# A change to a kernel

A Trainium2 kernel in raw Bass. Each change is traced through the code before it is run; then its result is given, and at the end why.

## The inputs

From the reference program:

~~~python
D_MODEL = 1024
BATCH = 1
SEQ = 512
DEPTH = 2
DEC_BATCH = 1
DEC_SEQ = 64
PAST_LEN = 128
CHUNK = 64
N_PAR_LAYERS = (DEPTH + 1) // 2
N_GM_LAYERS = DEPTH // 2
POOL_WINDOWS = (2, 4, 8, 16)
POOL_GROUPS = 4
POOL_GROUP_DIM = D_MODEL // 8
POOL_WIDTH = POOL_GROUPS * POOL_GROUP_DIM
POOL_STATE = max(POOL_WINDOWS) - 1
N_HEADS = 8
HEAD_DIM = D_MODEL // 16
N_KV_HEADS = 4
Q_PER_KV = N_HEADS // N_KV_HEADS
ATT_WIDTH = N_HEADS * HEAD_DIM
N_IDX_HEADS = 8
IDX_DIM = 64
TOPK_MAX = 256
Q_BLOCK = 128
ROPE_THETA = 500000.0
MIX_WIDTH = POOL_WIDTH + ATT_WIDTH
GM_CHUNK = 128
GM_HALF = D_MODEL
GM_GROUPS = 8
GM_GROUP_DIM = GM_HALF // GM_GROUPS
N_EXPERT_GROUPS = 4
EXPERTS_PER_GROUP = 8
N_EXPERTS = N_EXPERT_GROUPS * EXPERTS_PER_GROUP
TOPK_IN_GROUP = 2
D_EXPERT = D_MODEL // 4
MOE_BLOCK = 128
RMS_EPS = 1e-6
LN_EPS = 1e-5
kernel_name = "hybrid_pool_dsa_gmlp_hmoe_stream_step"
~~~

The reference program's inputs, by name, type and shape:

~~~text
x_prompt: float32 [1, 512, 1024]
x_sample: float32 [1, 64, 1024]
cache_k: float32 [1, 1, 128, 4, 64]
cache_v: float32 [1, 1, 128, 4, 64]
cache_idx_k: float32 [1, 1, 128, 64]
state_pool: float32 [1, 1, 15, 512]
norm_mix: float32 [2, 1024]
norm_ffn: float32 [2, 1024]
norm_final: float32 [1024]
par_w_in: float32 [1, 1024, 2120]
par_pool_w: float32 [1, 4, 128, 128]
par_pool_scale: float32 [1, 512]
par_w_out: float32 [1, 1024, 1024]
gm_w_in: float32 [1, 1024, 2048]
gm_ln_g: float32 [1, 1024]
gm_ln_b: float32 [1, 1024]
gm_ws: float32 [1, 8, 128, 128]
gm_bs: float32 [1, 8, 128]
gm_w_out: float32 [1, 1024, 1024]
moe_router_group: float32 [2, 1024, 4]
moe_router_expert: float32 [2, 1024, 32]
moe_w_gate: float32 [2, 32, 1024, 256]
moe_w_up: float32 [2, 32, 1024, 256]
moe_w_down: float32 [2, 32, 256, 1024]
~~~

## The kernel

This version passes the check below. Parts that the changes do not touch are left out, as marked.

~~~python
from contextlib import ExitStack
import numpy as np
import concourse.bass as bass
from concourse import mybir
F32 = mybir.dt.float32
F32R = mybir.dt.float32r
BF16 = mybir.dt.bfloat16
I32 = mybir.dt.int32
U32 = mybir.dt.uint32
ALU = mybir.AluOpType
ACT = mybir.ActivationFunctionType
AX = mybir.AxisListType
P = 128
D = 1024
C = D // P
TP, TS = 512, 64
T = TP + TS
PAST = 128
ROWS = [P] * (TP // P) + [TS]
T0 = [P * j for j in range(len(ROWS))]
NT = len(ROWS)
# ... lines 22 to 39 left out
COLUMN = list(range(AFTER)) + [PAIRS] + list(range(AFTER, PAIRS))
# ... lines 41 to 92 left out
def build(nc, a, out):
    es = ExitStack()
    with es:
        sb = lambda name, shape, dt=F32: es.enter_context(nc.sbuf_tensor(name, shape, dt))
        sem = lambda name: es.enter_context(nc.semaphore(name))
        ps = [es.enter_context(nc.psum_tensor(f"bank{i}", [P, 512], F32)) for i in range(8)]
        dram = lambda name, shape, dt=F32: nc.dram_tensor(name, shape, dt, kind="Internal").ap()
        h_rows = [dram(f"h_rows{l}", [T, D]) for l in range(2)]
        y_rows = [dram(f"y_rows{l}", [2 * T, D]) for l in range(2)]
        x = sb("x", [P, NT, D])
# ... lines 103 to 107 left out
        mid = sb("mid", [P, 7168])
        dw_at = place()
        dw = sb("dw", [P, 2, C, 512])
        gain = sb("gain", [P, D])
# ... lines 112 to 115 left out
        st = sb("st", [P, 64])
        eps = sb("eps", [P, 3])
# ... lines 118 to 120 left out
        gates = sb("gates", [P, NT, 2])
# ... lines 122 to 130 left out
        at = [0]
        def cut(mem, n):
            v = mem[:, at[0]:at[0] + n]
            at[0] += n
            return v
        qiT = cut(ring, 4 * T).rearrange("p (a t) -> p a t", a=4)
        kiT = cut(ring, TP)
        kiTs = cut(ring, PAST + TS)
        kic = cut(ring, 64)
        kdi = cut(ring, 256).rearrange("p (b n) -> p b n", b=2)
        rl = cut(ring, 4096).rearrange("p (a n) -> p a n", a=8)
        kdc = rl[:, 6:8, :].rearrange("p a n -> p (a n)")[:, 0:640].rearrange("p (a n) -> p a n", a=5)
        assert at[0] <= 8192
        at[0] = 8192
        R = cut(ring, NT * QKV).rearrange("p (j n) -> p j n", j=NT)
        qT = cut(ring, 4 * T).rearrange("p (a t) -> p a t", a=4)
        kT = cut(ring, NKV * TP).rearrange("p (a t) -> p a t", a=NKV)
        kTs = cut(ring, NKV * (PAST + TS)).rearrange("p (a t) -> p a t", a=NKV)
        index = cut(ring, NT * TP).rearrange("p (j n) -> p j n", j=NT)
        vc = cut(ring, 256)
        assert at[0] <= 24576
        wgu = [ring[:, 12288 * b:12288 * b + 8192].rearrange("p (e w c n) -> p e w c n", e=2, w=2, c=C) for b in range(2)]
        wgu.append(dw[:, :, :, :].rearrange("p e c n -> p (e c n)").rearrange("p (e w c n) -> p e w c n", e=2, w=2, c=C))
        wdn = [ring[:, 12288 * b + 8192:12288 * b + 12288].rearrange("p (e c n) -> p e c n", e=2, c=2) for b in range(2)]
        wdn.append(hT[:, :, :].rearrange("p c t -> p (c t)")[:, 0:4096].rearrange("p (e c n) -> p e c n", e=2, c=2))
        ut = mid[:, 0:2 * T].rearrange("p (b n) -> p b n", b=2)
        um = mid[:, 2 * T:3 * T]
        lng, lnb = ring[:, 20480:21504], ring[:, 21504:22528]
        wsr = ring[:, 22528:23552].rearrange("p (g n) -> p g n", g=8)
# ... lines 160 to 165 stand in the diff
        kd = mid[:, 5120:6144].rearrange("p (b a n) -> p b a n", b=2, a=4)
        hTn = mid[:, 5120:6144].rearrange("p (c t) -> p c t", c=C)
        junk = mid[:, 6144:6656].bitcast(BF16)
        hT4 = mid[:, 6656:7168].rearrange("p (c t) -> p c t", c=C)
        ckr = mid[:, 2048:2304]
        dT = mid[:, 0:4 * T].rearrange("p (g t) -> p g t", g=NG)
        line = mid[:, 2304:2304 + NG * LINE].rearrange("p (g t) -> p g t", g=NG)
        ta, tb = mid[:, 4728:4728 + LINE], mid[:, 4728 + LINE:4728 + 2 * LINE]
        pool_out = [ta[:, 0:PW_], tb[:, 0:PW_]]
        heads_in = [[R[:, j, lo + P * g:lo + P * (g + 1)] for lo in (OQI, OQ) for g in range(4)] for j in range(NT)]
        rt = mid[:, 6144:6528].rearrange("p (a n) -> p a n", a=4)
        pw = mid[:, 6528:7040].rearrange("p (g n) -> p g n", g=NG)
        sp15 = sb("sp15", [HIST, 512])
        xg = hr
        xT = mid[:, 2048:4096].rearrange("p (b c n) -> p b c n", b=2, c=C)
        yb = mid[:, 4096:6144].rearrange("p (b n) -> p b n", b=2)
        sg, hh = mid[:, 6144:6400], mid[:, 6400:6656]
        hhT = mid[:, 6656:7168].rearrange("p (b c n) -> p b c n", b=2, c=2)
        cb = ring[:, 10240:20480].rearrange("p (j k n) -> p j k n", j=NT, k=2)
        v = mid[:, 2048:7168].rearrange("p (j n) -> p j n", j=NT)
        hTf = ring[:, 0:C * T].rearrange("p (c t) -> p c t", c=C)
        rounded = lambda name, shape, at: nc.alloc_sbuf_tensor_at(name, shape, F32R, offset=at)
        hTl = rounded("hT_low", [P, C, T], ring_at)
        hTh = rounded("hT_high", [P, C, T], hT_at)
        dwl = rounded("dw_low", [P, 2, C, 512], dw_at)
        high = [rounded(f"dw_high{i}", [P, C, 512], ring_at + 4 * lo) for i, lo in enumerate((4608, 8704))] * 3
        gTh = rounded("gated_high", [P, C, T], ring_at + 4 * 12800)
        gTl = rounded("gated_low", [P, C, T], ring_at + 4 * 17408)
        rq = mid[:, 2048:6144]
# ... lines 195 to 239 left out
        s_cache, s_gain, s_wr = sem("cache_loaded"), sem("gain_loaded"), sem("router_loaded")
# ... lines 241 to 243 left out
        s_ssq, s_h, s_tp, s_ht = sem("squares"), sem("rows_normed"), sem("rows_turned"), sem("hT_written")
        s_eps = sem("eps_set")
        s_gx, s_rt4, s_rc4 = sem("last_rows_by_gain"), sem("last_rows_turned"), sem("last_rows_copied")
# ... lines 247 to 250 left out
        s_res = sem("residual_added")
# ... lines 252 to 263 left out
        s_ge, s_gat = sem("gate_exp"), sem("gates")
# ... lines 265 to 270 left out
        s_lg3, s_lgc, s_root4, s_xt1 = (sem("logits_of_three_tiles"), sem("three_tiles_logits_copied"), sem("last_root"),
# ... lines 272 to 285 left out
        s_cl = [sem(f"y_loaded{j}") for j in range(NT)]
# ... lines 287 to 302 left out
        UNIT = {t: n for n, t in enumerate(t for t in tasks if t[0] not in ("turn", "index"))}
# ... lines 304 to 317 left out
        def _(sp):
# ... lines 319 to 334 left out
            def load_gain(n):
                src = [a["norm_mix"][0], a["norm_ffn"][0], a["norm_mix"][1], a["norm_ffn"][1], a["norm_final"]][n]
                if n:
                    sp.wait_ge(s_h, NT * n)
                sp.dma_start(gain[:, :], src.partition_broadcast(P)).then_inc(s_gain, 16)
# ... lines 340 to 344 left out
            def weights(w, l, e, dst, signal):
                sp.dma_start(dst, a[w][l, bass.ds(e, 1)].rearrange("e (p c) n -> p (e c) n", c=C)).then_inc(signal, 16)
# ... lines 347 to 350 left out
            def downs(l, es_, dst, signal):
                for k in range(2):
                    sp.dma_start(dst[:, k], a["moe_w_down"][l, bass.ds(es_[k], 1)]
                                 .rearrange("e (p c) n -> p (e c) n", c=2)).then_inc(signal, 16)
            def store_rows(n, l, tiles=range(NT)):
                for j in tiles:
                    sp.wait_ge(s_h, NT * n + j + 1)
                    sp.dma_start(h_rows[l][T0[j]:T0[j] + ROWS[j], :], row(n, j)[0:ROWS[j], :]).then_inc(s_hst[j % 2], 16)
            def experts(l):
# ... lines 360 to 369 left out
                sp.wait_ge(s_ord, l + 1)
                fill(3, 0, 1)
                for i in range(4, 8):
                    fill(i, i % 3, i - 2)
                with sp.Fori(4, AFTER // 2) as r:
                    fill(2 * r, 0, 2 * r - 1)
                    fill(2 * r + 1, 1, 2 * r)
                fill(AFTER, 0, AFTER - 1)
                for i in range(AFTER + 1, PAIRS):
                    fill(i, i % 2, i)
                if l == 0:
                    dense(7)
                sp.wait_ge(s_ovf, l + 1)
                npairs = sp.value_load(ovf[0:1, NOV + 1:NOV + 2], min_val=0, max_val=NOV // 2)
                with sp.If(npairs > 0):
                    with sp.Fori(0, npairs) as m:
                        sp.wait_ge(o_d[l], m + 1)
                        es_ = [sp.value_load(ovf[0:1, bass.ds(2 * m + k, 1)], min_val=0, max_val=NE - 1) for k in range(2)]
                        for k, e in enumerate(es_):
                            weights("moe_w_gate", l, e, wgu[0][:, k, 0], o_wga[l])
                        for k, e in enumerate(es_):
                            weights("moe_w_up", l, e, wgu[0][:, k, 1], o_wgu[l])
                        for k, e in enumerate(es_):
                            sp.dma_start(wdn[0][:, k], a["moe_w_down"][l, bass.ds(e, 1)]
                                         .rearrange("e (p c) n -> p (e c) n", c=2)).then_inc(o_wd[l], 16)
                with sp.Else():
                    pass
            def third_pair(l, k):
                sp.wait_ge(s_dwf, 6 * (l + 1) + 1 - k)
# ... lines 399 to 405 stand in the diff
            load_gain(0)
            sp.dma_start(con[:, :], a["con"]).then_inc(s_con, 16)
            sp.dma_start(x[:, 1, :], a["x_prompt"][0, P:2 * P, :]).then_inc(s_xl[1], 16)
            dense(0)
            for j in range(2, 4):
                sp.dma_start(x[:, j, :], a["x_prompt"][0, P * j:P * j + P, :]).then_inc(s_xl[j], 16)
            sp.dma_start(x[0:TS, 4, :], a["x_sample"][0]).then_inc(s_xl[4], 16)
            sp.dma_start(kic, a["cache_idx_k"][0, 0]).then_inc(s_cache, 16)
            sp.dma_start(ckr, a["cache_k"][0, 0].rearrange("s h d -> s (h d)")).then_inc(s_cache, 16)
            sp.dma_start(vc, a["cache_v"][0, 0].rearrange("s h d -> s (h d)")).then_inc(s_cache, 16)
            sp.dma_start(sp15[:, :], a["state_pool"][0, 0]).then_inc(s_cache, 16)
            dense(1)
            sp.dma_start(pscale[:, :], a["par_pool_scale"][0].rearrange("(g p) -> p g", p=P), allow_slow_non_contiguous=True).then_inc(s_small, 16)
            load_router(0)
            sp.wait_ge(s_ssq, NT)
            sp.dma_start(pw[:, :, :], a["par_pool_w"][0].rearrange("g c d -> c g d")).then_inc(s_pwl, 16)
            load_gain(1)
            for q in range(2, 5):
                dense(q)
            sp.wait_ge(s_pev, UNIT["state", 1] + 1)
            for k in range(2):
                sp.dma_start(out[5 + 4 * k][0, 0], pool_out[k][0:HIST, :]).then_inc(s_poo, 16)
            dense(5)
            sp.wait_ge(s_ia, 4 * NIH)
            gate_ups(0, (0, 1), 0)
            dense(6)
            downs(0, (4, 5), wdn[2], s_wd[2])
            sp.wait_ge(s_rope, 2 * NT)
            for o, lo, w in ((2, OK_, 256), (3, OV, 256), (4, OKI, 64)):
                dst = out[o][0, 0] if o == 4 else out[o][0, 0].rearrange("t h d -> t (h d)")
                sp.dma_start(dst.rearrange("(j p) n -> p j n", p=P), R[:, 0:4, lo:lo + w]).then_inc(s_kvo, 16)
                dst = out[o + 4][0, 0] if o == 4 else out[o + 4][0, 0].rearrange("t h d -> t (h d)")
                sp.dma_start(dst, R[0:TS, 4, lo:lo + w]).then_inc(s_kvo, 16)
# ... lines 439 to 454 left out
            combine(0)
            dense(8)
            for b in range(2):
                sp.dma_start(*((lng, a["gm_ln_g"][0].partition_broadcast(P)) if b else
                               (lnb, a["gm_ln_b"][0].partition_broadcast(P)))).then_inc(s_gml, 16)
            sp.dma_start(wsr, a["gm_ws"][0].rearrange("g t s -> t g s")).then_inc(s_gml, 16)
            load_router(1)
            load_gain(3)
            dense(9)
            sp.wait_ge(s_wst, 1)
            sp.dma_start(gbT, a["gm_bs"][0].partition_broadcast(P)).then_inc(s_gbt, 16)
            dense(10)
            sp.wait_ge(s_ln, NT)
            sp.dma_start(out[10][0, 0], v[0:TS, 4, :]).then_inc(s_gvo, 16)
            dense(11)
            dense(12)
            gate_ups(1, (0, 1), 0, (0,))
            downs(1, (4, 5), wdn[2], s_wd[2])
            third_pair(1, 1)
            gate_ups(1, (0, 1), 0, (1,))
            store_rows(3, 1, range(0, 3))
            sp.wait_ge(s_dwf, 13)
            downs(1, (0, 1), wdn[0], s_wd[0])
            store_rows(3, 1, range(3, 4))
            gate_ups(1, (2, 3), 1, (0,))
            store_rows(3, 1, range(4, NT))
            gate_ups(1, (2, 3), 1, (1,))
            for b in range(2):
                sp.wait_ge(s_xg[b], 16 * FILLED[b] + 16)
            third_pair(1, 0)
            downs(1, (2, 3), wdn[1], s_wd[1])
# ... lines 486 to 493 stand in the diff
            sp.wait_ge(s_hst[1], 16 * 6)
            sp.wait_ge(s_gvo, 16)
            sp.wait_ge(s_poo, 16 * 2)
        @block.gpsimd
        def _(pool):
            done = [0]
            def link(ins):
                done[0] += 1
                ins.then_inc(s_pc, 1)
                pool.wait_ge(s_pc, done[0])
            pool.memset(st[:, 18:46], 1.0).then_inc(s_eps, 1)
# ... lines 505 to 510 stand in the diff
            pool.wait_ge(s_pev, UNIT["pool", 7] + 1)
            pool.wait_ge(s_pz, 1)
            pool.wait_ge(s_te, 1)
            for g in range(NG):
                src, w = line[:, g, :], 1
                for i in range(g + 1):
                    dst = (ta, tb)[i % 2]
                    w *= 2
                    link(pool.tensor_tensor(dst[:, w - 1:LINE], src[:, w - 1:LINE], src[:, w - 1 - w // 2:LINE - w // 2], ALU.add))
                    src = dst
                dst = (ta, tb)[(g + 1) % 2]
                pool.tensor_tensor(dst[:, XP0:XP0 + 16], src[:, XP0:XP0 + 16], c_("rcnt", NG)[:, g, :], ALU.mult)
                link(pool.tensor_scalar(dst[:, XP0 + 16:LINE], src[:, XP0 + 16:LINE], 1.0 / w, None, ALU.mult))
                pool.tensor_tensor(dT[:, g, 0:TP], dst[:, XP0:XP0 + TP], line[:, g, XP0:XP0 + TP], ALU.subtract)
                link(pool.tensor_tensor(dT[:, g, TP:T], dst[:, XS0:LINE], line[:, g, XS0:LINE], ALU.subtract))
                pool.nop().then_inc(s_dt, 1)
            def carry(signal, to, before):
                pool.wait_ge(signal, before)
                pool.tensor_tensor(cell[:, to:to + 1], cell[:, 4:5], cell[:, 5:6], ALU.add).then_inc(signal, 1)
            def gather(l, n, b, signal):
                pool.indirect_dma_start(xg[:, b, :], None, h_rows[l], bass.IndirectOffsetOnAxis(ap=tab[:, n, 0:1], axis=0),
                                        bounds_check=T - 1, oob_is_err=False).then_inc(signal, 16)
            def scatter(l, i, b):
                pool.wait_ge(s_yea, i + 1 + STEPS * l)
                pool.wait_ge(s_yed, i + 1 + STEPS * l)
                pool.indirect_dma_start(y_rows[l], bass.IndirectOffsetOnAxis(ap=tab[:, COLUMN[i], 1:2], axis=0), yb[:, b, :], None,
                                        bounds_check=2 * T - 1, oob_is_err=False).then_inc(s_sc[b], 16)
            def weights_low(q):
                for k in range(2):
                    pool.wait_ge(s_hi, 2 * (q - 7) + k + 1)
                    part = dw[:, q % 2, 4 * k:4 * k + 4, :]
                    pool.tensor_tensor(dwl[:, q % 2, 4 * k:4 * k + 4, :], part, high[q - 7][:, 4 * k:4 * k + 4, :].bitcast(F32),
                                       ALU.subtract).then_inc(s_lo, 1)
            def hT_low(j, written, before):
                pool.wait_ge(written, before + j + 1)
                cols = slice(T0[j], T0[j] + ROWS[j])
                pool.tensor_tensor(hTl[:, :, cols], hTf[:, :, cols], hTh[:, :, cols].bitcast(F32), ALU.subtract).then_inc(s_hl, 1)
            for l in range(2):
# ... lines 549 to 568 left out
                    pool.tensor_tensor(cell[:, 2 * l + 1:2 * l + 2], cell[:, 4:5], cell[:, 5:6], ALU.add).then_inc(o_cry[l], 1)
                    pool.wait_ge(s_sc[1], 16 * FILLED[1] * (l + 1))
                    pool.nop().then_inc(o_fr[l], 1)
                    with pool.Fori(0, npairs) as m:
                        pool.wait_ge(o_t[l], m + 1)
                        carry(o_cry[l], 2 * l + 1, 7 * m + 1)
                        pool.tensor_copy(gix[:, :], tab[:, bass.ds(m + STEPS + 1, 1), :].rearrange("p a v -> p (a v)")).then_inc(o_cry[l], 1)
                        carry(o_cry[l], 2 * l + 1, 7 * m + 3)
                        pool.indirect_dma_start(xg[:, 1, :], None, h_rows[l], bass.IndirectOffsetOnAxis(ap=gix[:, 0:1], axis=0),
                                                bounds_check=T - 1, oob_is_err=False).then_inc(o_xg[l], 16)
                        pool.wait_ge(o_y[l], 2 * m + 2)
                        carry(o_cry[l], 2 * l + 1, 7 * m + 4)
                        pool.tensor_copy(six[:, :], tab[:, bass.ds(m + STEPS, 1), :].rearrange("p a v -> p (a v)")).then_inc(o_cry[l], 1)
                        carry(o_cry[l], 2 * l + 1, 7 * m + 6)
                        pool.indirect_dma_start(y_rows[l], bass.IndirectOffsetOnAxis(ap=six[:, 1:2], axis=0), yb[:, 1, :], None,
                                                bounds_check=2 * T - 1, oob_is_err=False).then_inc(o_sc[l], 16)
                        pool.wait_ge(o_sc[l], 16 * m + 16)
                        pool.wait_ge(o_xg[l], 16 * m + 32)
                        carry(o_cry[l], 2 * l + 1, 7 * m + 7)
                        pool.nop().then_inc(o_fr[l], 1)
                with pool.Else():
                    pass
                for b in range(2):
                    pool.wait_ge(s_sc[b], 16 * FILLED[b] * (l + 1))
                pool.wait_ge(o_xg[l], 16)
                pool.nop().then_inc(s_moe[l], 1)
                if l == 0:
                    for j in range(NT):
                        hT_low(j, s_ht, TURNS[2])
# ... lines 598 to 603 stand in the diff
                return act.activation(dst, src, ACT.Copy, scale=scale)
            def split(q):
                act.wait_ge(s_dw[q % 2], 16 * (q // 2 + 1))
                if q == 8:
                    act.wait_ge(s_res, 15)
                elif q > 8:
                    act.wait_ge(s_dwf, q - 1)
                for k in range(2):
                    copy(high[q - 7][:, 4 * k:4 * k + 4, :], dw[:, q % 2, 4 * k:4 * k + 4, :]).then_inc(s_hi, 1)
            def turned(j, dsts, low=None, at=None):
                low = 2 * (j % 2) if low is None else low
                at = T0[j] if at is None else at
                for dst in dsts:
                    for k in range(2):
                        ins = copy(dst[:, 4 * k:4 * k + 4, at:at + ROWS[j]],
                                   ps[low + k][:, :].rearrange("p (c t) -> p c t", c=4)[:, :, 0:ROWS[j]])
                return ins
            def square(n, j, before):
                if n == 0:
                    act.wait_ge(s_xl[j], 16)
                else:
                    act.wait_ge(s_res, before)
                act.activation(junk[0:ROWS[j], :], x[0:ROWS[j], j, :], ACT.Square, scale=D ** -0.5,
                               accum_out=st[0:ROWS[j], j:j + 1]).then_inc(s_ssq, 1)
                act.wait_ge(s_ssq, NT * n + j + 1)
                act.activation(st[0:ROWS[j], 5 + j:6 + j], st[0:ROWS[j], j:j + 1], ACT.Sqrt, bias=eps[0:ROWS[j], 0:1]).then_inc(s_rs, 1)
            def hT_copy(n, j, low=None):
                act.wait_ge(s_tp, TURNS[n] + j + 1)
                if n in (1, 3):
# ... lines 633 to 638 left out
            def last_copy(l, hf):
                act.wait_ge(s_rt4, 2 * l + hf + 1)
                copy(hT4[:, 4 * hf:4 * hf + 4, :], ps[hf][:, :].rearrange("p (c t) -> p c t", c=4)[:, :, 0:TS]).then_inc(s_rc4, 1)
            def last_rows(l):
                act.wait_ge(s_root4, l + 1)
                copy(row(2 * l + 1, 4)[0:TS, :], row(2 * l + 1, 4)[0:TS, :], st[0:TS, 18:19]).then_inc(s_h, 1)
            def norm(n):
                before = lambda j: [0, 10, 15, 25, 30][n] - NT + j + 1
                ahead = n % 2 == 0
                if ahead:
                    square(n, 0, before(0))
                for j in range(NT):
                    if n == 3 and j == NT - 1:
                        last_copy(1, 0)
                    if not ahead:
                        square(n, j, before(j))
                    elif j + 1 < NT:
                        square(n, j + 1, before(j + 1))
                        if n == 2 and j + 1 == NT - 1:
                            split(8)
                    if n == 3 and j == NT - 1:
                        last_copy(1, 1)
                        last_rows(1)
                    elif n < 4:
                        hT_copy(n, j)
            act.wait_ge(s_eps, 3)
            act.activation(eps[:, 2:3], eps[:, 0:1], ACT.Sqrt)
            norm(0)
            def proj_copy(q, j):
# ... lines 668 to 670 left out
                if ROWS[j] == P:
                    copy(R[:, j, order(q):order(q) + QC], acc[:, 0:QC]).then_inc(s_pev, 1)
                else:
                    h = QC // 2
                    copy(R[0:TS, j, order(q):order(q) + h], acc[0:TS, 0:h])
                    copy(R[0:TS, j, order(q) + h:order(q) + QC], acc[TS:P, 0:h]).then_inc(s_pev, 1)
            def heads_turned(j):
# ... lines 678 to 680 left out
                copy(qT[:, :, T0[j]:T0[j] + ROWS[j]], b0[:, :, 0:ROWS[j]], -SCALE)
                dst = kT[:, :, T0[j]:T0[j] + P] if j < 4 else kTs[:, :, PAST:PAST + TS]
                copy(dst, b1[:, :, 0:ROWS[j]]).then_inc(s_te, 1)
            for task in tasks:
                if task[0] == "proj":
                    proj_copy(task[1], task[2])
                elif task[0] == "pool":
# ... lines 688 to 691 left out
                    if m % 2 == 0:
                        copy(line[:, g, XP0:XP0 + HALF], acc[:, 0:HALF]).then_inc(s_pev, 1)
                    else:
                        copy(line[:, g, XP0 + HALF:XP0 + TP], acc[:, 0:TP - HALF])
                        copy(line[:, g, XS0:LINE], acc[:, TP - HALF:HALF]).then_inc(s_pev, 1)
                elif task[0] == "state":
# ... lines 698 to 700 left out
                    copy(pool_out[task[1]][0:HIST, :], unit_bank(n)[0:HIST, :]).then_inc(s_pev, 1)
                elif task[0] == "map":
# ... lines 703 to 706 left out
                    if g < NG:
                        copy(R[:, 0:4, OQI + P * g:OQI + P * (g + 1)], acc[:, :].rearrange("p (j t) -> p j t", j=4),
                             pscale[:, g:g + 1]).then_inc(s_pev, 1)
                    else:
                        for k in range(NG):
                            ins = copy(heads_in[4][k][:, 0:TS], acc[:, TS * k:TS * (k + 1)], pscale[:, k:k + 1])
                        ins.then_inc(s_pev, 1)
                elif task[0] == "turn":
# ... lines 715 to 721 left out
                    if i == 0:
                        copy(kiTs[:, 0:PAST], b0[:, 0, :])
                        copy(line[:, :, XS0 - HIST:XS0], ps[0][:, 128:192].rearrange("p (g n) -> p g n", g=4)[:, :, 0:HIST])
                        copy(kTs[:, :, 0:PAST], b1).then_inc(s_te, 1)
                    else:
                        j = i - 1
                        copy(qiT[:, :, T0[j]:T0[j] + ROWS[j]], b0[:, :, 0:ROWS[j]])
                        dst = kiT[:, T0[j]:T0[j] + P] if j < 4 else kiTs[:, PAST:PAST + TS]
                        copy(dst, b1[:, 0, 0:ROWS[j]]).then_inc(s_te, 1)
# ... lines 731 to 738 left out
            def exp(u):
# ... lines 740 to 742 left out
                act.activation(sm[0:r, u % 4, 0:n], sm[0:r, u % 4, 0:n], ACT.Exp, bias=st[0:r, 20 + u % 4:21 + u % 4],
                               scale=-1.0, accum_out=st[0:r, 10 + u % 4:11 + u % 4]).then_inc(s_ex, 1)
            def probsT(u):
# ... lines 746 to 751 left out
                src, dst = (z.rearrange("p (c n) -> p c n", c=4) for z in (ps[u % 2][:, :], pT[:, u % 2, :]))
                if b < 4:
                    copy(dst[:, 0:b + 1, :], src[:, 0:b + 1, :]).then_inc(s_pte, 1)
                else:
                    copy(dst[:, 0, 0:TS], src[:, 0, 0:TS])
                    copy(dst[0:TS, 1, 0:TS], src[0:TS, 1, 0:TS]).then_inc(s_pte, 1)
            def heads(g):
                b, k = g // NKV, g % NKV
                act.wait_ge(s_pv, 2 * g + 2)
                copy(heads_in[b][4 + k][:, 0:ROWS[b]], ps[4][:, 0:ROWS[b]]).then_inc(s_oe, 1)
            exp(0)
            exp(1)
            for g in range(NP2):
# ... lines 765 to 774 left out
                if g >= 8:
                    j = g // 4 - 2
                    if g % 4 == 0:
                        square(1, j, 2 * j + 2)
                    elif g % 4 == 2:
                        hT_copy(1, j, 0)
            act.activation(eps[:, 2:3], eps[:, 0:1], ACT.Sqrt)
            square(1, 3, 8)
            hT_copy(1, 3, 2)
            last_copy(0, 0)
            square(1, 4, 10)
            last_copy(0, 1)
            last_rows(0)
            def experts(l):
# ... lines 789 to 791 left out
                def turned(i, b, first=False, halves=2):
# ... lines 793 to 795 left out
                    for k in range(halves):
                        ins = copy(xT[:, b, 4 * k:4 * k + 4, :], ps[k][:, :].rearrange("p (c t) -> p c t", c=4))
                    ins.then_inc(s_xte, 1)
                def rest(i, b, g, first=False, last=False):
# ... lines 800 to 808 left out
                    copy(yb[:, b, 512:1024], ps[7][:, :]).then_inc(s_yea, 1)
# ... lines 810 to 819 left out
                with act.If(npairs > 0):
                    with act.Fori(0, npairs) as m:
                        act.wait_ge(o_t[l], m + 1)
                        for k in range(2):
                            ins = copy(xT[:, 1, 4 * k:4 * k + 4, :], ps[k][:, :].rearrange("p (c t) -> p c t", c=4))
# ... lines 825 to 829 left out
                        copy(yb[:, 1, 512:1024], ps[7][:, :]).then_inc(o_y[l], 1)
# ... lines 831 to 833 left out
            act.activation(eps[:, 2:3], eps[:, 0:1], ACT.Sqrt)
            split(7)
            norm(2)
            for n in range(2 * NT):
                j = n % NT
                if n == NT + 1:
                    split(9)
                act.wait_ge(s_gps, n + 1)
                act.activation(v[0:ROWS[j], j, (n // NT) * 512:(n // NT + 1) * 512], ps[4 + n % 4][0:ROWS[j], :],
                               ACT.Gelu_apprx_tanh).then_inc(s_gev, 1)
            def v_roots():
                act.wait_ge(s_va, NT)
                act.activation(st[:, 46:51], st[:, 37:46:2], ACT.Sqrt, bias=eps[:, 1:2]).then_inc(s_vr, 1)
            def u_gelu(n):
                act.wait_ge(s_gps, 2 * NT + n + 1)
                if n >= 2:
                    act.wait_ge(s_gtl, n - 1)
                for k in range(2):
                    ins = act.activation(ut[:, n % 2, k * HALF:(k + 1) * HALF], ps[u_bank(n) + k][:, 0:HALF], ACT.Gelu_apprx_tanh)
                ins.then_inc(s_gev, 1)
            def gated_high(n):
                act.wait_ge(s_gu, n + 1)
                copy(gTh[:, n, :], ut[:, n % 2, :]).then_inc(s_gth, 1)
            v_roots()
            u_gelu(0)
            for n in range(C):
                if n + 1 < C:
                    u_gelu(n + 1)
                gated_high(n)
                if n in (0, 4):
                    split(10 + n // 4)
            split(12)
# ... lines 866 to 873 stand in the diff
            def link(ins):
                done[0] += 1
                ins.then_inc(s_dc, 1)
                dve.wait_ge(s_dc, done[0])
            def inverse_root(r, square, root, e, dst):
                link(dve.reciprocal(dst, root))
                link(dve.scalar_tensor_tensor(st[0:r, 60:61], square, e, dst, ALU.add, ALU.mult))
                link(dve.tensor_scalar(st[0:r, 60:61], st[0:r, 60:61], dst, 3.0, ALU.mult, ALU.subtract))
                link(dve.scalar_tensor_tensor(dst, st[0:r, 60:61], -0.5, dst, ALU.mult, ALU.mult))
            def norm_tile(n, j):
                r = ROWS[j]
                dve.wait_ge(s_rs, NT * n + j + 1)
                inverse_root(r, st[0:r, j:j + 1], st[0:r, 5 + j:6 + j], 1e-6, st[0:r, 14 + j:15 + j])
                if n in (1, 3) and j == NT - 1:
                    dve.nop().then_inc(s_root4, 1)
                    return
                if j >= 2 and n < 4:
                    dve.wait_ge(s_tp, TURNS[n] + j - 1)
                if j >= 2 and n in (1, 3):
                    dve.wait_ge(s_hst[j % 2], 16 * ((3 - j % 2) * (n // 2) + j // 2))
                dve.scalar_tensor_tensor(row(n, j)[0:r, :], x[0:r, j, :], st[0:r, 14 + j:15 + j], gain[0:r, :],
                                         ALU.mult, ALU.mult).then_inc(s_h, 1)
            def last_by_gain(n, hf):
                cols = slice(hf * 512, hf * 512 + 512)
                if hf == 0:
                    dve.wait_ge(s_tp, TURNS[n] + 3)
                    dve.wait_ge(s_hst[0], 16 * (3 * (n // 2) + 2))
                dve.wait_ge(s_res, (9 + hf, 20 + 5 * hf)[n // 2])
                dve.tensor_tensor(row(n, 4)[0:TS, cols], x[0:TS, 4, cols], gain[0:TS, cols], ALU.mult).then_inc(s_gx, 1)
            def norm(n, first):
                first(0)
                dve.wait_ge(s_gain, 16 * (n + 1))
                for j in range(NT):
                    if j + 1 < NT:
                        first(j + 1)
                    norm_tile(n, j)
            def rope(j, lo, nh, dup, dst_n):
# ... lines 911 to 920 left out
                dve.tensor_tensor(x1, t[0], t[1], ALU.subtract)
# ... lines 922 to 928 left out
            norm(0, lambda j: None)
# ... lines 930 to 981 left out
            def masked(u):
# ... lines 983 to 991 left out
                dve.tensor_tensor_reduce(sm[0:r, u % 4, 0:n], ps[2 + u % 2][0:r, 0:n], index[0:r, b, 0:n], 1.0, 3.0e38,
                                         ALU.add, ALU.min, st[0:r, 20 + u % 4:21 + u % 4]).then_inc(s_sm, 1)
            def normed(u):
# ... lines 995 to 997 left out
                link(dve.reciprocal(st[0:r, 56 + u % 2:57 + u % 2], st[0:r, 10 + u % 4:11 + u % 4]))
                dve.tensor_scalar(sm[0:r, u % 4, 0:n], sm[0:r, u % 4, 0:n], st[0:r, 56 + u % 2:57 + u % 2], None,
                                  ALU.mult).then_inc(s_pr, 1)
            def tile_add(n):
# ... lines 1002 to 1006 left out
                if r == P:
                    dve.tensor_tensor(xs, xs, acc[0:r, :], ALU.add).then_inc(s_res, 1)
                else:
                    dve.tensor_tensor(xs[:, 0:256], xs[:, 0:256], acc[0:r, 0:256], ALU.add)
                    dve.tensor_tensor(xs[:, 256:512], xs[:, 256:512], acc[r:P, 0:256], ALU.add).then_inc(s_res, 1)
            def choose(lo, hi):
# ... lines 1013 to 1016 left out
                link(dve.tensor_tensor(lg4, lg4, mg[:, t, :].to_broadcast([P, n, NGRP]), ALU.subtract))
# ... lines 1018 to 1028 left out
                dve.tensor_tensor(gdf[:, t, 0:1], me[:, t, 1:2], me[:, t, 0:1], ALU.subtract)
# ... lines 1030 to 1043 left out
            for g in range(NP2):
# ... lines 1045 to 1051 left out
                elif g == 4:
                    dve.wait_ge(s_pev, NPRE)
                    dve.memset(ps[6][64:P, 144:180], 0.0).then_inc(s_lz, 1)
                    dve.wait_ge(s_gain, 32)
# ... lines 1056 to 1069 left out
            def dense_out(k):
                dve.wait_ge(s_gev, 2 * NT + C)
                dve.memset(ps[4][64:P, 144:180], 0.0).then_inc(s_lz, 1)
                dve.wait_ge(s_gain, 16 * (2 * k + 2))
                for n in range(2 * NT):
# ... lines 1075 to 1078 left out
                    dve.tensor_tensor(xs, xs, out_bank(n)[0:r, :], ALU.add).then_inc(s_res, 1)
# ... lines 1080 to 1086 left out
            def route(l):
# ... lines 1088 to 1090 left out
                link(dve.tensor_scalar(ls[:, 4, :], logit_bank[l][:, 144:180], st[:, 18:19], None, ALU.mult))
# ... lines 1092 to 1104 left out
                link(dve.tensor_tensor(dlt, exc, c_("base"), ALU.subtract))
# ... lines 1106 to 1134 left out
                link(dve.tensor_tensor(by_half(step_), by_half(c_("kept")), ret, ALU.subtract))
# ... lines 1136 to 1144 left out
                dve.scalar_tensor_tensor(gap, colp[:, KEPT // 2:KEPT // 2 + 1], had, now, ALU.mult, ALU.subtract)
                link(dve.scalar_tensor_tensor(moved, c_("iota")[:, 0:PAIRS], float(KEPT // 2), mine, ALU.is_equal, ALU.subtract))
                link(dve.scalar_tensor_tensor(colv, moved, gap, colp, ALU.mult, ALU.subtract))
# ... lines 1148 to 1163 left out
                link(dve.reciprocal(gates[:, :, 0:1], gdf[:, :, 0:1]))
                dve.tensor_tensor(gates[:, :, 1:2], gates[:, :, 0:1], gsm[:, :, 1:2], ALU.mult).then_inc(s_gat, 1)
# ... lines 1166 to 1201 left out
            def combine(l, j):
                r = ROWS[j]
                dve.wait_ge(s_cl[j], 16 * (l + 1))
                link(dve.scalar_tensor_tensor(x[0:r, j, :], cb[0:r, j, 0, :], gates[0:r, j, 0:1], x[0:r, j, :],
                                              ALU.mult, ALU.add))
                dve.scalar_tensor_tensor(x[0:r, j, :], cb[0:r, j, 1, :], gates[0:r, j, 1:2], x[0:r, j, :],
                                         ALU.mult, ALU.add).then_inc(s_res, 1)
            route(0)
            experts(0)
            for k in range(2):
                dve.wait_ge(s_hi, k + 1)
                part = dw[:, 1, 4 * k:4 * k + 4, :]
                dve.tensor_tensor(dwl[:, 1, 4 * k:4 * k + 4, :], part, high[0][:, 4 * k:4 * k + 4, :].bitcast(F32),
                                  ALU.subtract).then_inc(s_lo, 1)
            norm(2, lambda j: combine(0, j))
            for k in range(2):
                dve.wait_ge(s_hi, 3 + k)
                part = dw[:, 0, 4 * k:4 * k + 4, :]
                dve.tensor_tensor(dwl[:, 0, 4 * k:4 * k + 4, :], part, high[1][:, 4 * k:4 * k + 4, :].bitcast(F32),
                                  ALU.subtract).then_inc(s_lo, 1)
# ... lines 1222 to 1227 left out
            for j in range(NT):
                r = ROWS[j]
                dve.wait_ge(s_gev, NT + j + 1)
                for k in range(2):
                    ins = dve.bn_stats(st[0:r, 24 + 6 * k:30 + 6 * k], v[0:r, j, k * 512:k * 512 + 512])
                link(ins)
                dve.bn_aggr(st[0:r, 36 + 2 * j:38 + 2 * j], st[0:r, 24:36]).then_inc(s_va, 1)
                dve.wait_ge(s_va, j + 1)
                dve.scalar_tensor_tensor(v[0:r, j, :], v[0:r, j, :], st[0:r, 36 + 2 * j:37 + 2 * j], lng[0:r, :], ALU.subtract, ALU.mult).then_inc(s_vc, 1)
            dve.wait_ge(s_vc, NT)
            dve.wait_ge(s_vr, 1)
            var, inv, t5 = st[:, 37:46:2], st[:, 51:56], st[:, 56:61]
            link(dve.reciprocal(inv, st[:, 46:51]))
            link(dve.scalar_tensor_tensor(t5, var, 1e-5, inv, ALU.add, ALU.mult))
            link(dve.tensor_tensor(t5, t5, inv, ALU.mult))
            link(dve.tensor_scalar(t5, t5, -3.0, -0.5, ALU.add, ALU.mult))
            link(dve.tensor_tensor(inv, inv, t5, ALU.mult))
            for j in range(NT):
                r = ROWS[j]
                dve.scalar_tensor_tensor(v[0:r, j, :], v[0:r, j, :], st[0:r, 51 + j:52 + j], lnb[0:r, :], ALU.mult, ALU.add).then_inc(s_ln, 1)
            def gate(n):
                lo = 2 * (n % 2)
                dve.wait_ge(s_mx, n + 1)
                dve.wait_ge(s_gbt, 16)
                if n:
                    dve.wait_ge(s_gu, n)
                dve.tensor_tensor(um[:, 0:TP].rearrange("p (j t) -> p j t", j=4), ps[lo][:, :].rearrange("p (j t) -> p j t", j=4),
                                  gbT[:, n, :].unsqueeze(1).to_broadcast([P, 4, P]), ALU.add)
                dve.tensor_tensor(um[:, TP:T], ps[lo + 1][:, 0:TS], gbT[:, n, 0:TS], ALU.add).then_inc(s_mxe, 1)
                dve.wait_ge(s_mxe, n + 1)
                dve.wait_ge(s_gev, 2 * NT + n + 1)
                dve.tensor_tensor(ut[:, n % 2, :], ut[:, n % 2, :], um, ALU.mult).then_inc(s_gu, 1)
                dve.wait_ge(s_gth, n + 1)
                dve.tensor_tensor(gTl[:, n, :], ut[:, n % 2, :], gTh[:, n, :].bitcast(F32), ALU.subtract).then_inc(s_gtl, 1)
            for n in range(C):
                gate(n)
# ... lines 1264 to 1270 stand in the diff
                return pe.transpose(dst, src, ident[0:k, 0:k])
            def norm_turn(n, j, low=None):
                r = ROWS[j]
                pe.wait_ge(s_h, NT * n + j + 1)
                if low is None:
                    low = 2 * (j % 2)
                    if j >= 2:
                        pe.wait_ge(s_ht, TURNS[n] + j - 1)
                for c in range(C):
                    src = row(n, j)[0:r, c * P:(c + 1) * P] if n in (1, 3) else row(n, j)[0:r, c:D:C]
                    ins = turn(ps[low + c // 4][:, (c % 4) * P:(c % 4) * P + r], src, r)
                ins.then_inc(s_tp, 1)
            pe.wait_ge(s_con, 16)
            norm_turn(0, 0)
            norm_turn(0, 1)
            def split_product(acc, q, j, hi, lo, ready=None, between=None):
                cols = slice(T0[j], T0[j] + ROWS[j])
                for c in range(C):
                    if between is not None:
                        between(c)
                    if ready is not None:
                        pe.wait_ge(ready, c + 1)
                    for n, (left, right) in enumerate(((hi, high[q - 7]), (hi, dwl[:, q % 2]), (lo, high[q - 7]))):
                        ins = pe.matmul(acc, left[:, c, cols], right[:, c, :],
                                        start=(c == 0 and n == 0), stop=(c == C - 1 and n == 2))
                return ins
            def late_low_product(acc, q, j, hi, lo, between):
                cols = slice(T0[j], T0[j] + ROWS[j])
                pe.wait_ge(s_hth, j + 1)
                for c in range(C):
                    if c == C // 2:
                        between()
                    for n, right in enumerate((high[q - 7], dwl[:, q % 2])):
# ... lines 1304 to 1425 left out
            def last_turn(l, hf):
                pe.wait_ge(s_gx, 2 * l + hf + 1)
                if hf == 0:
                    pe.wait_ge(s_ht, TURNS[2 * l + 1] + 3)
                for c in range(4):
                    ins = turn(ps[hf][:, c * P:c * P + TS], row(2 * l + 1, 4)[0:TS, (4 * hf + c) * P:(4 * hf + c + 1) * P], TS)
# ... lines 1432 to 1460 left out
            def probs_turn(g):
# ... lines 1462 to 1468 left out
                for u in (2 * g, 2 * g + 1):
                    pe.wait_ge(s_pr, u + 1)
                    for c, (k, _) in enumerate(chunks(b)):
                        ins = turn(ps[u % 2][0:k, c * P:c * P + r], sm[0:r, u % 4, c * P:c * P + k], r)
                    ins.then_inc(s_ptp, 1)
            def values(g):
# ... lines 1475 to 1482 left out
                for c, (k, vals) in enumerate(ch):
# ... lines 1484 to 1488 left out
            def out_steps(n):
# ... lines 1490 to 1494 left out
                if n >= 2:
                    pe.wait_ge(s_res, n - 1)
# ... lines 1497 to 1533 left out
            def dense_out(k):
                for n in range(2 * NT):
# ... lines 1536 to 1541 left out
                    if n >= 3:
                        pe.wait_ge(s_res, 15 * k + n - 2)
# ... lines 1544 to 1579 left out
            def experts(l):
                def turn_rows(b):
                    for c in range(C):
                        ins = turn(ps[c // 4][:, (c % 4) * P:(c % 4 + 1) * P], xg[:, b, c:D:C], P)
# ... lines 1584 to 1689 left out
            def u_in(n):
# ... lines 1691 to 1694 left out
                for c in range(C):
                    for i, (w, rows) in enumerate(((high[q - 7], hTh), (dwl[:, q % 2], hTh), (high[q - 7], hTl))):
# ... lines 1697 to 1728 left out
_OUTS = [(1, TP, D), (1, TS, D), (1, 1, TP, NKV, HD), (1, 1, TP, NKV, HD), (1, 1, TP, HD), (1, 1, HIST, PW_),
         (1, 1, TS, NKV, HD), (1, 1, TS, NKV, HD), (1, 1, TS, HD), (1, 1, HIST, PW_), (1, 1, TS, D)]
def kernel(**inputs):
# ... lines 1732 to 1740 left out
    outs = [nc.dram_tensor(f"out_{i}", shape, F32, kind="ExternalOutput").ap() for i, shape in enumerate(_OUTS)]
# ... lines 1742 to 1744 left out
~~~

## The check

Each version is built for the chip and then run in the instruction-level simulator with its race detector on. The run must end, and the outputs must be finite and agree with the reference within bounds. A version can fail by a data race, a semaphore race, a deadlock, NaN or inf, wrong values, a read of memory that it has not written, or a refusal by the build. The simulator fills memory that was never written with NaN and refuses most reads of bytes that still belong to an earlier tile.

## Change 1, to the kernel above

~~~diff
--- before.py
+++ after.py
@@ -160,6 +160,7 @@
         gbT = wsr
         wsm = ring[:, 23552:24576].rearrange("p (g n) -> p g n", g=8)
         hr = mid[:, 0:2048].rearrange("p (b n) -> p b n", b=2)
+        LAST = [NT - 1] + list(range(NT - 1))
         row = lambda n, j: mid[:, j * D:(j + 1) * D] if n == 4 else hr[:, j % 2, :]
         sm = mid[:, 2048:4096].rearrange("p (a n) -> p a n", a=4)
         pT = mid[:, 4096:5120].rearrange("p (a n) -> p a n", a=2)
@@ -399,7 +400,7 @@
                 gate_ups(l, (4, 5), 2, (k,))
             def combine(l):
                 sp.wait_ge(s_moe[l], 1)
-                for j in range(NT):
+                for j in (LAST if l else range(NT)):
                     sp.dma_start(cb[0:ROWS[j], j], y_rows[l][2 * T0[j]:2 * (T0[j] + ROWS[j]), :]
                                  .rearrange("(p k) n -> p k n", k=2)).then_inc(s_cl[j], 16)
             sp.dma_start(x[:, 0, :], a["x_prompt"][0, 0:P, :]).then_inc(s_xl[0], 16)
@@ -486,8 +487,8 @@
             load_gain(4)
             experts(1)
             combine(1)
-            for j in range(NT):
-                sp.wait_ge(s_h, 4 * NT + j + 1)
+            for k, j in enumerate(LAST):
+                sp.wait_ge(s_h, 4 * NT + k + 1)
                 dst = out[0][0, T0[j]:T0[j] + P, :] if j < 4 else out[1][0]
                 sp.dma_start(dst, row(4, j)[0:ROWS[j], :]).then_inc(s_hst[j % 2], 16)
             sp.wait_ge(s_hst[0], 16 * 9)
@@ -505,6 +506,7 @@
             pool.memset(eps[:, 0:1], 1e-6).then_inc(s_eps, 1)
             pool.memset(eps[:, 1:2], 1e-5).then_inc(s_eps, 1)
             link(pool.memset(cell[:, :], 0.0))
+            link(pool.memset(st[:, 62:63], -0.5))
             pool.memset(line[:, :, 0:HIST], 0.0).then_inc(s_pz, 1)
             link(pool.memset(index[:, 0, 0:P], 0.0))
             pool.memset(index[0:64, 0, 64:P], FAR).then_inc(s_m0, 1)
@@ -598,6 +600,15 @@
                     pool.wait_ge(s_lo, 4)
                     for q in range(9, 13):
                         weights_low(q)
+            for k, j in enumerate(LAST):
+                r = ROWS[j]
+                pool.wait_ge(s_ssq, 4 * NT + k + 1)
+                square, dst, t = st[0:r, j:j + 1], st[0:r, 14 + j:15 + j], st[0:r, 5 + j:6 + j]
+                link(pool.tensor_scalar(t, square, 1e-6, None, ALU.add))
+                link(pool.tensor_tensor(dst, t, st[0:r, 62:63], ALU.pow))
+                link(pool.tensor_tensor(t, t, dst, ALU.mult))
+                link(pool.tensor_scalar(t, t, dst, 3.0, ALU.mult, ALU.subtract))
+                pool.tensor_scalar(dst, t, -0.5, dst, ALU.mult, ALU.mult).then_inc(s_root4, 1)
         @block.scalar
         def _(act):
             def copy(dst, src, scale=1.0):
@@ -866,8 +877,19 @@
             act.wait_ge(s_gvo, 16)
             norm(3)
             experts(1)
-            act.activation(eps[:, 2:3], eps[:, 0:1], ACT.Sqrt)
-            norm(4)
+            def last_square(k):
+                j = LAST[k]
+                act.wait_ge(s_ssq, 4 * NT + k)
+                act.wait_ge(s_res, 5 * NT + k + 1)
+                act.activation(junk[0:ROWS[j], :], x[0:ROWS[j], j, :], ACT.Square, scale=D ** -0.5,
+                               accum_out=st[0:ROWS[j], j:j + 1]).then_inc(s_ssq, 1)
+            last_square(0)
+            for k, j in enumerate(LAST):
+                if k + 1 < NT:
+                    last_square(k + 1)
+                act.wait_ge(s_root4, 2 + k + 1)
+                act.wait_ge(s_gx, 4 + k + 1)
+                copy(row(4, j)[0:ROWS[j], :], row(4, j)[0:ROWS[j], :], st[0:ROWS[j], 14 + j:15 + j]).then_inc(s_h, 1)
         @block.vector
         def _(dve):
             done = [0]
@@ -1264,7 +1286,23 @@
             dense_out(1)
             route(1)
             experts(1)
-            norm(4, lambda j: combine(1, j))
+            def final_by_gain(k):
+                j = LAST[k]
+                r = ROWS[j]
+                dve.wait_ge(s_res, 5 * NT + k + 1)
+                dve.tensor_tensor(row(4, j)[0:r, :], x[0:r, j, :], gain[0:r, :], ALU.mult).then_inc(s_gx, 1)
+            for k, j in enumerate(LAST):
+                r = ROWS[j]
+                dve.wait_ge(s_cl[j], 32)
+                link(dve.scalar_tensor_tensor(x[0:r, j, :], cb[0:r, j, 0, :], gates[0:r, j, 0:1], x[0:r, j, :],
+                                              ALU.mult, ALU.add))
+                if k:
+                    final_by_gain(k - 1)
+                else:
+                    dve.wait_ge(s_gain, 16 * 5)
+                dve.scalar_tensor_tensor(x[0:r, j, :], cb[0:r, j, 1, :], gates[0:r, j, 1:2], x[0:r, j, :],
+                                         ALU.mult, ALU.add).then_inc(s_res, 1)
+            final_by_gain(NT - 1)
         @block.tensor
         def _(pe):
             def turn(dst, src, k):
~~~

### Trace

1. The hunks in order.
 - `LAST = [NT - 1] + list(range(NT - 1))` is [4, 0, 1, 2, 3].
 - SP `combine(l)`: for l=1 the loads of `cb` run in LAST order, still on `s_cl[j]`.
 - SP final stores: LAST order, waiting on `s_h` 20+k+1, and incrementing `s_hst[j % 2]`.
 - Pool start: a linked memset of `st[:, 62:63]` to -0.5.
 - Pool end: five links per tile on `st` columns j, 5+j, 14+j and 62; waits on `s_ssq`, increments `s_root4`.
 - Scalar: `norm(4)` and its table-warming Sqrt give way to `last_square` and a scaled in-place copy of `row(4, j)`; semaphores `s_ssq`, `s_res`, `s_root4`, `s_gx`, `s_h`.
 - Vector: `norm(4, ...)` gives way to an inlined combine plus `final_by_gain`; semaphores `s_cl`, `s_gain`, `s_res`, `s_gx`.

2. Counts at entry. `s_ssq` has had five increments in each of four norms: 20. `s_h` has also reached 20, since `last_rows` supplies the fifth of norms 1 and 3. `s_root4` has two, from `dve.nop().then_inc(s_root4, 1)` at n=1 and n=3. `s_gx` has four, two halves in each of two norms. `s_res` is 25 by the old `before` table, where 30 − 5 + 0 + 1 = 26 was the first tile's wait. The constants 4*NT, 2, 4 and 5*NT agree with these.

3. Vector by hand.
 - k=0, j=4: waits `s_cl[4]` ≥ 32, the linked multiply-add runs, then `s_gain` ≥ 80, then the second add makes `s_res` 26.
 - k=1, j=0: linked add, then `final_by_gain(0)` waits `s_res` ≥ 26, which is already issued, and writes `row(4, 4)`; `s_gx` becomes 5. The second add makes 27.
 - k=4, j=3: `final_by_gain(3)` waits 29, the add makes 30, and the trailing `final_by_gain(4)` waits 30 and makes `s_gx` 9.
 The Trainium skill's VectorE page warns that program order does not make a same-engine read-after-write safe. Both dependent pairs here carry a wait: `link` between the adds, and `s_res` before x is read.

4. Scalar by hand. `last_square(0)` needs `s_ssq` 20 and `s_res` 26. In loop k=0, `last_square(1)` needs `s_ssq` 21 and `s_res` 27, then `s_root4` ≥ 3 and `s_gx` ≥ 5, and the copy makes `s_h` 21. At k=2, `last_square(3)` needs 23 and 29, then 5 and 7. At k=4 no square is left; it needs `s_root4` 7 and `s_gx` 9, and `s_h` ends at 25. The square's wait on the previous `s_ssq` orders the rewrites of `junk`.

5. Can the three engines block each other? Vector waits only on SP loads and its own semaphores. Pool waits only on `s_ssq`, which depends on Vector's `s_res`. Scalar waits on both and neither waits on it. SP waits on `s_h` last, after `combine(1)` has been issued. `load_gain(4)` needs `s_h` 20, reached by norm 3. No cycle.

6. Could another increment meet one of these waits? `s_root4` moves from Vector to Pool, but Pool's first increment follows `s_ssq` 21, which follows Scalar's wait in `last_rows(1)` for 2. `s_h` values 21 to 25 come from Scalar alone, after every earlier value was consumed. `s_gx` past 4 is Vector alone. Each threshold has one producing sequence.

7. The row buffer. `row(4, 4)` is `mid[:, 4096:5120]`, which is `yb[:, 0]`, a scatter source, and it is now written first. Is the scatter still reading? Pool waits `s_sc[b]` to 16*FILLED[b]*2 and each overflow scatter's `o_sc` before incrementing `s_moe[1]`; SP waits on `s_moe[1]` before any `cb` load, and Vector waits `s_cl[4]`. Rows 0 and 1 cover `xg`; the prefetch is covered by `pool.wait_ge(o_xg[l], 16)`. Rows 2 and 3 cover `xT`, whose readers precede the y that was scattered. `junk` starts at 6144, past 5120, so squares do not touch rows.

8. Order of the in-place copy against the store. Vector's gain product signals `s_gx`, Scalar copies after it, SP stores after `s_h` 20+k+1 for j=LAST[k]. Tile 4 is stored from k=0, with its destination chosen as `out[1][0]`. Even j gives three stores and odd j two in any order, so the closing thresholds on `s_hst` are unchanged.

9. The statistics columns. For j=4, `dst` is `st[0:64, 18:19]`, which `route(1)` reads as a scale over all partitions and `last_rows(1)` reads on Scalar. Pool's write follows `s_res` 26, so it follows `route(1)` on Vector, and Scalar's read precedes `last_square(0)` and fed the expert data. Columns 5+j were last read by linked reciprocals of norm 3. Column 62 is written at the start by Pool and waited on; the printed `st` uses stop at 61. Whether an omitted line uses 62 cannot be seen.

10. Pool arithmetic. t = s+eps; dst = t^-0.5; t = t·dst; t = t·dst − 3; dst = −0.5·t·dst, which is dst·(3 − (s+eps)·dst²)/2, the right Newton step. `square` already holds the mean, by `scale=D ** -0.5`. Each dependent pair is linked, and the last increments `s_root4`. All operands are SBUF, [r, 1], fp32, so the ban on PSUM for GpSimd does not bite.

11. Is `ALU.pow` in a Pool `tensor_tensor` legal? The Trainium skill does not say. The exponent is supplied as a tensor column, and the later steps mix one immediate with one [P, 1] pointer, a form Vector's `inverse_root` also uses. This legality stays an open, modest risk.

12. Removed blocks. The Sqrt into `eps[:, 2:3]` only warmed a table. The `s_rs` increments of norm 4 go together with `norm_tile`'s waits for them. The `s_gain` 80 wait is kept at k=0, before the first `final_by_gain`. `combine(0, j)` on Vector remains for l=0, and SP's l=0 loads keep `range(NT)`.

13. Weighing. No printed line yields a race, deadlock or wrong number. The riskiest new access is Vector's early write of `row(4, 4)` over `yb[:, 0]`, closed by `sp.wait_ge(s_moe[l], 1)` followed by `dve.wait_ge(s_cl[j], 32)`. The residual doubts are a refusal of `pow` on Pool and an unseen use of column 62 or of the name `LAST`. The version is expected to pass.

Verdict before the run: it passes the check (chance of passing: 82 in 100).

### Result

The version passed the check.

## Why change 1 passed

A near version failed with a data race:

~~~text
RaceCondition: Single-core race (core 0)
WRITE(mid) without proper synchronization with prior op WRITE(mid) which is Activation instruction #490, but this WRITE is only synchronized with Activation instructions through #489.
Prior Instruction I-2813 : ACT Activation wait:S[residual_added]>=26 out=[dt.bfloat16@mid_set+12288:[[14336, 64], [1, 1024]], dt.float32@st_set+4:[[64, 64], [1, 1]]] in=[dt.float32@x_set+4096:[[5120, 64], [1, 1024]], 0, 0.03125, 0] func=ActivationFunctionType.Square  update:S[squares]++1
[cut]
~~~

From that version to this one:

~~~diff
--- before.py
+++ after.py
@@ -604,5 +604,5 @@
                 r = ROWS[j]
                 pool.wait_ge(s_ssq, 4 * NT + k + 1)
-                square, dst, t = st[0:r, j:j + 1], st[0:r, 14 + j:15 + j], st[0:r, 61:62]
+                square, dst, t = st[0:r, j:j + 1], st[0:r, 14 + j:15 + j], st[0:r, 5 + j:6 + j]
                 link(pool.tensor_scalar(t, square, 1e-6, None, ALU.add))
                 link(pool.tensor_tensor(dst, t, st[0:r, 62:63], ALU.pow))
@@ -880,4 +880,5 @@
             def last_square(k):
                 j = LAST[k]
+                act.wait_ge(s_ssq, 4 * NT + k)
                 act.wait_ge(s_res, 5 * NT + k + 1)
                 act.activation(junk[0:ROWS[j], :], x[0:ROWS[j], j, :], ACT.Square, scale=D ** -0.5,
~~~

The easiest place to break was `junk`. Each `last_square(k)` writes the same bytes, `mid[:, 6144:6656]` as bf16, and, but for the first wait in `last_square`, Scalar would run `last_square(k + 1)` before it waits for anything that depends on square k.

The near version lacked `act.wait_ge(s_ssq, 4 * NT + k)`. Its message names the first write: a Square over 64 partitions with `wait:S[residual_added]>=26`, so k=0, j=4. The second write to `mid` has no printed id; likely it is `last_square(1)`, which waits only for `s_res` 27. That count comes from Vector and says nothing about Square #490 having finished. The rule is the message's: a later write on Activation to the same bytes still needs synchronization with the earlier one. With the line, square 1 waits for `s_ssq` 21, which only the completion of square 0 supplies; square 4 waits for 24. In the passing kernel, `square` was protected by its own `act.wait_ge(s_ssq, NT * n + j + 1)` before the Sqrt.

The other differing line gives Pool's scratch `t` a column per tile, `5 + j`, in place of column 61. The message does not mention `st` as the conflict, so whether that column alone would have failed is not run.

The trace in hindsight. The forecast was right. Step 4 decided it: "The square's wait on the previous `s_ssq` orders the rewrites of `junk`" is the line whose absence failed.

Step 1 is false in "five links per tile": Pool makes four `link` calls per tile, and the fifth instruction increments `s_root4` without a link, which changes nothing in the verdict. Step 5 is false in "Scalar waits on both and neither waits on it": Pool waits for `s_ssq` 21 to 25, which Scalar increments. There is still no cycle, because square k is issued before Scalar waits for `s_root4` 3+k, and Vector waits on nothing of Scalar's here.

The result settles step 11 for build and simulator: `ALU.pow` on Pool with the tensor exponent is accepted and accurate enough. Its behaviour on the chip is not run. Step 9's doubt over an unseen use of column 62 caused no failure; it rested on left-out lines.

To carry over. When a loop on one engine is reordered so that the next iteration's write to a shared discard buffer is issued early, check that it waits for the previous write's own completion count or for something that depends on it (or that an explicit drain stands between the two); a wait on another engine's progress that does not depend on the previous write does not order the two.
